# A change to a kernel

A Trainium2 kernel in Tile. Each change is traced through the code before it is run; then its result is given, and at the end why.

## The inputs

From the reference program:

~~~python
D_MODEL = 1024
BATCH = 1
SEQ = 1024
DEPTH = 2
EPS = 1e-6
ROPE_THETA = 10000.0
MASK_VALUE = -1e30
DN_HEADS = 4
DN_DK = 128
DN_DV = 128
DN_CONV = 4
DN_CHUNK = 64
SC_CHANNELS = 512
SC_CONV = 3
HG_HEADS = 4
HG_DK = 128
HG_DV = 128
HG_CHUNK = 64
SWA_PATTERNS = ((128, 1), (512, 4), (2048, 16))
SWA_HEADS = 4
SWA_DH = 128
FFN_HIDDEN = -(-8 * D_MODEL // (3 * 256)) * 256
DN_W = DN_HEADS * DN_DK
DN_VW = DN_HEADS * DN_DV
AB_SPLITS = (2 * DN_W + DN_VW, DN_VW, DN_HEADS, DN_HEADS, SC_CHANNELS, SC_CHANNELS, SC_CHANNELS)
AB_IN = sum(AB_SPLITS)
AB_OUT = DN_VW + SC_CHANNELS
HG_W = HG_HEADS * HG_DK
HG_VW = HG_HEADS * HG_DV
SWA_W = len(SWA_PATTERNS) * SWA_HEADS * SWA_DH
CD_SPLITS = (HG_W, HG_W, HG_VW, HG_VW, SWA_W, SWA_W, SWA_W)
CD_IN = sum(CD_SPLITS)
CD_OUT = HG_VW + SWA_HEADS * SWA_DH
N_EVEN = (DEPTH + 1) // 2
N_ODD = DEPTH // 2
kernel_name = 'hybrid_deltanet_shortconv_hgrn2_dilated_swa'
_drawn_inputs = setup_inputs
def setup_inputs(seed: int = 0) -> dict:
    key = jax.random.key(seed)
    keys = iter(jax.random.split(key, 24))
    f32 = jnp.float32
    def dense(shape, fan_in):
        return jax.random.normal(next(keys), shape, f32) * (fan_in ** -0.5)
    def gain(shape):
        return 1.0 + 0.02 * jax.random.normal(next(keys), shape, f32)
    x = jax.random.normal(next(keys), (BATCH, SEQ, D_MODEL), f32)
    norm_mix_g = gain((DEPTH, D_MODEL))
    norm_ffn_g = gain((DEPTH, D_MODEL))
    norm_final_g = gain((D_MODEL,))
    ab_w_in = dense((N_EVEN, D_MODEL, AB_IN), D_MODEL)
    dn_conv_w = dense((N_EVEN, DN_CONV, 2 * DN_W + DN_VW), DN_CONV)
    dn_a_log = jnp.log(jax.random.uniform(next(keys), (N_EVEN, DN_HEADS), f32, 1.0, 16.0))
    dt = jnp.exp(jax.random.uniform(next(keys), (N_EVEN, DN_HEADS), f32, math.log(1e-3), math.log(1e-1)))
    dn_dt_bias = dt + jnp.log(-jnp.expm1(-dt))
    dn_norm_g = gain((N_EVEN, DN_DV))
    sc_conv_w = dense((N_EVEN, SC_CONV, SC_CHANNELS), SC_CONV)
    ab_w_out = dense((N_EVEN, AB_OUT, D_MODEL), AB_OUT)
    cd_w_in = dense((N_ODD, D_MODEL, CD_IN), D_MODEL)
    hg_lower_bounds = 0.1 * jax.random.normal(next(keys), (N_ODD, HG_W), f32)
    hg_norm_g = gain((N_ODD, HG_DV))
    cd_w_out = dense((N_ODD, CD_OUT, D_MODEL), CD_OUT)
    ffn_w_gate = dense((DEPTH, D_MODEL, FFN_HIDDEN), D_MODEL)
    ffn_w_up = dense((DEPTH, D_MODEL, FFN_HIDDEN), D_MODEL)
    ffn_w_down = dense((DEPTH, FFN_HIDDEN, D_MODEL), FFN_HIDDEN)
    return {'x': x, 'norm_mix_g': norm_mix_g, 'norm_ffn_g': norm_ffn_g, 'norm_final_g': norm_final_g,
            'ab_w_in': ab_w_in, 'dn_conv_w': dn_conv_w, 'dn_a_log': dn_a_log, 'dn_dt_bias': dn_dt_bias,
            'dn_norm_g': dn_norm_g, 'sc_conv_w': sc_conv_w, 'ab_w_out': ab_w_out,
            'cd_w_in': cd_w_in, 'hg_lower_bounds': hg_lower_bounds, 'hg_norm_g': hg_norm_g,
            'cd_w_out': cd_w_out, 'ffn_w_gate': ffn_w_gate, 'ffn_w_up': ffn_w_up, 'ffn_w_down': ffn_w_down}
def setup_inputs(seed=0):
    import zlib
    import numpy as np
    out = dict(_drawn_inputs(seed))
    spreads = {}
    factors = {'norm_ffn_g': 3.262, 'norm_final_g': 2.998, 'dn_norm_g': 7.178, 'hg_norm_g': 8.0}
    for name, (base, spread) in spreads.items():
        noise = np.random.default_rng([zlib.crc32(name.encode()), seed]).standard_normal(out[name].shape)
        drawn = base * np.exp(spread * noise) if base else spread * noise
        out[name] = jnp.asarray(drawn.astype(out[name].dtype))
    for name, factor in factors.items():
        out[name] = (out[name] * factor).astype(out[name].dtype)
    return out
~~~

## The kernel

This version passes the check below. Parts that the changes do not touch are left out, as marked.

~~~python
from contextlib import ExitStack
import numpy as np
import concourse.bass as bass
import concourse.tile as tile
from concourse import mybir
from concourse._compat import with_exitstack
F32 = mybir.dt.float32
F32R = mybir.dt.float32r
I32 = mybir.dt.int32
AF = mybir.ActivationFunctionType
ALU = mybir.AluOpType
PSUM = bass.MemoryType.PSUM
DRAM = bass.MemoryType.DRAM
MULT, ADD, SUB, MAX, MIN = ALU.mult, ALU.add, ALU.subtract, ALU.max, ALU.min
P = 128
T_LEN = 1024
DM = 1024
KT = DM // P
NH = 2
HT = 512
# ... lines 21 to 28 left out
LV_SMALL = (1, 2, 4, 8, 16)
# ... lines 30 to 38 left out
def hybrid_trunk_kernel(ctx: ExitStack, tc: tile.TileContext, x_t, w_all, w_four, w_down, w_ba, vecs, c_f, c_i, c_rope, out):
    nc = tc.nc
    V, S, G, T = nc.vector, nc.scalar, nc.gpsimd, nc.tensor
# ... lines 42 to 50 left out
    ring = ctx.enter_context(pool("ring", side="right"))
    const = ctx.enter_context(pool("const", side="right"))
    ps = ctx.enter_context(pool("ps", space=PSUM))
    dr = ctx.enter_context(pool("dr", space=DRAM))
    cf = const.tile([P, C_RM], F32, name="cf")
    ci = const.tile([P, 5, 32], I32, name="ci")
    vec = const.tile([P, R_END], F32, name="vec")
    ident = cf[:, C_ID:C_ID + P]
    tri = cf[:, C_TRI:C_TRI + P]
    dmask = cf[:, C_DM:C_DM + P]
    dia32 = cf[:, C_DIA:C_DIA + 32]
    sel16 = cf[:16, C_SEL:C_SEL + 8]
    swam = cf[:, C_SWA:C_SWA + 256]
    swam2 = cf[:, C_SW2:C_SW2 + P]
# ... lines 65 to 71 left out
    def psg():
        return ps.tile([P, HT], F32, tag="g", name="psg", bufs=2)
    def psu():
        return ps.tile([P, HT], F32, tag="u", name="psu", bufs=3)
    def psm():
        return ps.tile([P, HT], F32, tag="m", name="psm", bufs=3)
# ... lines 78 to 81 left out
        return ring.tile([P, 2, DM], F32R, tag="w", name="w", bufs=4)
# ... lines 83 to 86 left out
            raw = ring.tile([P, DM], F32, tag="raw", name="raw", bufs=2)
# ... lines 88 to 109 left out
    class Trunk:
        def __init__(self, es):
            self.hp = es.enter_context(pool("trunk", side="right"))
            self.short = es.enter_context(ExitStack())
            self.p = self.short.enter_context(pool("tmp", side="right"))
            self.h = {}
            self.acc, self.sq = {}, {}
# ... lines 117 to 166 left out
        def scale(self, half, row, pb, ks=range(KT)):
# ... lines 168 to 188 left out
    class Up:
        def __init__(self, layer, left):
            self.layer, self.left, self.n = layer, left, 0
            self.hid = dr.tile([NH, NF, P, HT], F32, name=f"hid{layer}")
            self.units = {f: {} for f in range(NF)}
            self.x, self.y, self.z, self.u2, self.g1, self.c22 = {}, {}, {}, {}, {}, {}
            self.snaps = self.right = None
            self.loads = 0
        def raw(self, kind, f, spare=False):
            t = self.left.tile([P, DM], F32, tag="spare", name="raw", bufs=1) if spare else \
                ring.tile([P, DM], F32, tag="raw", name="raw", bufs=2)
# ... lines 200 to 410 left out
    def down(layer, hid, tr, hx, hr, src, step, after):
        slots = {}
# ... lines 413 to 415 left out
            raw = ring.tile([P, DM], F32, tag="raw", name="raw", bufs=2)
# ... lines 417 to 446 left out
        for half in range(NH):
# ... lines 448 to 460 left out
            for d in range(4, KT):
# ... lines 462 to 470 left out
                o = psu() if d % 2 else psm()
                part(o, range(NF))
                finish(half, d, o)
    def out_proj(name, cat_d, tr, src, order, half, hp):
# ... lines 475 to 482 left out
        for d0 in range(0, KT, 2):
            w = wload((name, d0), (name, d0 + 1))
            for i in range(2):
                o = proj(wk(w, i), qs, order, psg() if i else psu())
                h = tr.at(half, d0 + i)
                V.tensor_tensor(h, h, o, op=ADD)
                tr.piece(half, d0 + i)
                tr.save(half, d0 + i, hd[2 * layer][half])
                yield
    def mixer_ab(hn, rb, hp, close):
# ... lines 493 to 501 left out
        with ExitStack() as es:
            keep = hp
            fil = es.enter_context(pool("fil", side="right"))
            def b4(ap):
                return ap[:, None, :].to_broadcast([P, 8, 4])
# ... lines 507 to 513 left out
            def scalars():
                with ExitStack() as e2:
                    bp = e2.enter_context(pool("bap", side="right"))
                    ba = bp.tile([P, 8, 8], F32, name="ba")
                    sel = psm()
                    for half in range(NH):
                        o = psu()
                        for k in range(KT):
                            for j in range(2):
                                T.matmul(o[:16, :], wba[:, k, :], hk(hn[half], j, k),
# ... lines 524 to 526 left out
                        for tt in range(4):
                            T.matmul(sel[:, half * 32 + tt * 8:half * 32 + tt * 8 + 8], bat[:, tt * P:(tt + 1) * P],
# ... lines 529 to 532 left out
                    S.activation(t1, t1, AF.Exp, scale=-1.0)
                    V.tensor_scalar(t1, t1, 1.0, None, op0=ADD)
                    V.reciprocal(sca["beta"], t1)
                    V.tensor_tensor(t1, ba[:, :, 4:8], b4(vec[:, R_ADT + 4:R_ADT + 8]), op=ADD)
                    V.tensor_scalar(t2, t1, 0.0, None, op0=MAX)
                    V.scalar_tensor_tensor(t1, t1, 0.0, t2, op0=MIN, op1=SUB)
                    S.activation(t1, t1, AF.Exp)
                    V.tensor_scalar(t3, t1, 2.0, None, op0=ADD)
# ... lines 541 to 544 left out
                    for n in (15, 13, 11, 9, 7, 5, 3):
                        V.scalar_tensor_tensor(t4, t4, 1.0 / n, t3, op0=ADD, op1=MULT)
                    V.scalar_tensor_tensor(t4, t4, 1.0, t1, op0=ADD, op1=MULT)
                    V.scalar_tensor_tensor(t4, t4, 2.0, t2, op0=MULT, op1=ADD)
                    S.activation(na, vec[:, R_ADT:R_ADT + 4], AF.Exp)
                    V.scalar_tensor_tensor(sca["g"], t4, -1.0, b4(na), op0=MULT, op1=MULT)
                    o = psm()
                    g2 = sca["g"].rearrange("p c h -> p (c h)")
                    T.matmul(o[:, 0:32], tri, g2, start=True, stop=True)
                    T.matmul(o[:, 32:64], ones, g2, start=True, stop=True)
# ... lines 555 to 557 left out
                    o = psm()
                    T.transpose(o[:32, 0:P], sca["gc"].rearrange("p c h -> p (c h)"), ident)
# ... lines 560 to 563 left out
                    S.activation(t1, sca["gc"], AF.Exp)
# ... lines 565 to 567 left out
                    S.activation(sca["cu"], t2, AF.Exp)
                    S.activation(sca["gt"], sca["gl"], AF.Exp)
            def z_gate(h, half, w):
# ... lines 571 to 574 left out
                S.activation(th, sz, AF.Tanh, scale=0.5)
                V.scalar_tensor_tensor(sz, th, 1.0, sz, op0=ADD, op1=MULT)
                V.tensor_scalar(sz, sz, 0.5, None, op0=MULT)
                dma(scr_z[half, :, h, :], sz)
            def short_conv():
                for hh in range(2):
                    wb = wload(("abg", 2 * hh), ("abg", 2 * hh + 1))
                    for i in range(2):
# ... lines 583 to 586 left out
                        for half in range(NH):
# ... lines 588 to 594 left out
                            for j in range(3):
# ... lines 596 to 599 left out
                                else:
                                    V.scalar_tensor_tensor(a, src, wj, a, op0=MULT, op1=ADD)
# ... lines 602 to 606 left out
            with ExitStack() as ea:
# ... lines 608 to 610 left out
                def conv_silu(h, which, w, half, carry, d):
# ... lines 612 to 622 left out
                    for j in range(4):
# ... lines 624 to 627 left out
                        else:
                            V.scalar_tensor_tensor(a, src, wj, a, op0=MULT, op1=ADD)
                    th = at("cth", p=fp)
                    S.activation(th, a, AF.Tanh, scale=0.5)
                    V.scalar_tensor_tensor(d, th, 1.0, a, op0=ADD, op1=MULT)
                def chunk_mats(h, half, kk, v):
# ... lines 634 to 636 left out
                    for i, (src, at0) in enumerate(((kk[:, 0, :], 0), (v, P), (kk[:, 1, :], None))):
                        o = psm()
                        for c in range(4):
                            T.transpose(o[:, c * P:(c + 1) * P], src[:, c * P:(c + 1) * P], ident)
                        if at0 is not None:
                            S.copy(cx[:, :, at0:at0 + P], o.rearrange("p (c d) -> p c d", c=4))
                        if at0 != P:
                            q2 = at("sqr")
                            for c in range(4):
                                S.activation(q2[:, c * P:(c + 1) * P], o[:, c * P:(c + 1) * P], AF.Square,
                                             accum_out=n8[:, i * 2 + c:i * 2 + c + 1])
                    V.tensor_scalar(n8, n8, 4 * EPS, None, op0=ADD)
# ... lines 649 to 656 left out
                    dma(bc, scr_d[h:h + 1, c0:c0 + 4, :].to_broadcast([P, 4, P]))
                    dm = at("dm", (4, P))
                    for c in range(4):
                        V.scalar_tensor_tensor(dm[:, c, :], bc[:, c, :], sca["gc"][:, c0 + c, h:h + 1],
                                               dmask, op0=SUB, op1=MIN)
                    S.activation(dm, dm, AF.Exp)
                    eg = at("eg", (4, P))
                    S.activation(eg, bc, AF.Exp)
                    V.tensor_tensor(cx[:, :, 3 * P:4 * P], kk[:, 1, :].rearrange("p (c t) -> p c t", c=4), eg, op=MULT)
                    nn = at("nn", (4, P))
                    for c2 in range(2):
                        o = psm()
                        for i in range(2):
                            c = c2 * 2 + i
                            T.matmul(o[:, i * 256:(i + 1) * 256].rearrange("p (a t) -> p a t", a=2),
                                     kk[:, 0, c * P:(c + 1) * P], kk[:, :, c * P:(c + 1) * P], start=True, stop=True)
# ... lines 673 to 680 left out
                    yield
                    o = psm()
                    for c in range(4):
                        T.transpose(o[:, c * P:(c + 1) * P], nn[:, c, :], ident)
                    V.tensor_tensor(cx[:, :, 4 * P:], o.rearrange("p (c s) -> p c s", c=4)[:, :, 0:96],
                                    bk[:, :, None].to_broadcast([P, 4, 96]), op=MULT)
                    dma(scr_c[c0:c0 + 4, :, h, :].rearrange("c p e -> p c e"), cx)
                for h in range(4):
                    wqk, wvz = first if h == 0 else (wload(("ab", h), ("ab", 4 + h)), wload(("ab", 8 + h), ("ab", 12 + h)))
                    carry = at("carry", (3, 3), p=fp)
                    for half in range(NH):
                        kk = at("kq", (2, HT), 3, fp)
                        v = at("vch", p=fp)
                        conv_silu(h, 0, wk(wqk, 0), half, carry, kk[:, 1, :])
                        conv_silu(h, 1, wk(wqk, 1), half, carry, kk[:, 0, :])
                        conv_silu(h, 2, wk(wvz, 0), half, carry, v)
                        z_gate(h, half, wk(wvz, 1))
                        if h == 0 and half == 0:
                            held = (kk, v)
                            continue
                        if h == 0:
                            scalars()
                            late = chunk_mats(0, 0, *held)
                            next(late)
                        nxt = chunk_mats(h, half, kk, v)
                        next(late, None)
                        next(nxt)
                        late = nxt
                next(late, None)
            front.close()
            with ExitStack() as eb:
# ... lines 712 to 722 left out
                o = psm()
                T.transpose(o[:32, 0:P], sca["bk"].rearrange("p c h -> p (c h)"), ident)
# ... lines 725 to 727 left out
                V.tensor_tensor(m, m, bkb[:, None, :].to_broadcast([P, 32, 32]), op=MULT)
                G.memset(y, 0.0)
                G.memset(y.rearrange("p a b -> p (a b)")[:, 0:1024:33], 1.0)
                for j in range(31, 0, -1):
                    w = 32 - j
                    tv = tp[:, 0:j * w].rearrange("p (i c) -> p i c", i=j)
                    V.tensor_tensor(tv, m[:, 0:j, j:j + 1].to_broadcast([P, j, w]),
                                    y[:, j:j + 1, j:32].to_broadcast([P, j, w]), op=MULT)
# ... lines 736 to 741 left out
                for i in range(2):
                    yt = bp.tile([P, 4, P], F32, name=f"yt{i}")
                    G.memset(yt, 0.0)
                    yts.append(yt)
                    x64 = bp.tile([64, 4, 64], F32, name=f"x64{i}")
                    G.memset(x64, 0.0)
                    x64s.append(x64)
                V.tensor_tensor(sca["c2"], sca["c2"], sca["rk"], op=MULT)
                V.tensor_tensor(sca["cu"], sca["cu"], sca["rk"], op=MULT)
                def hb(ap):
                    return ap[:, :, None].to_broadcast([P, 4, P])
# ... lines 753 to 757 left out
                def levels(c):
# ... lines 759 to 769 left out
                    lv = psm()
                    z1 = bt("z1", [4, 32])
                    for h in range(4):
                        for r in (0, 64):
                            T.matmul(lv[r:r + 32, h * 32:(h + 1) * 32], al[r + 32:r + 64, h, r:r + 32],
# ... lines 775 to 777 left out
                    for h in range(4):
                        for r in (0, 64):
                            T.matmul(lv[r:r + 32, P + h * 32:P + (h + 1) * 32], xd[r:r + 32, e0 + h, :],
# ... lines 781 to 787 left out
                    for h in range(4):
                        T.matmul(lv[0:64, 256 + h * 64:256 + (h + 1) * 64], al[64:128, h, 0:64],
                                 yt[64:128, h, 64:128], start=True, stop=True)
                    S.copy(z2, lv[0:64, 256:512].rearrange("p (h t) -> p h t", h=4))
                    lw = psm()
                    for h in range(4):
                        T.matmul(lw[0:64, h * 64:(h + 1) * 64], x64[:, h, :], z2[:, h, :], start=True, stop=True)
# ... lines 795 to 798 left out
                    if c:
                        y2 = bt("y2", bufs=1)
                        V.tensor_tensor(y2, yt, hb(sca["c2"][:, c, :]), op=MULT)
                        o = psm()
                        for h in range(4):
                            T.matmul(o[:, h * P:(h + 1) * P], cx[:, h, 0:P], y2[:, h, :], start=True, stop=True)
                        wts[c] = bt("wt")
                        S.copy(wts[c], v4(o))
                def recur(c):
                    cx, sp_ = cxs[c], sts[c]
                    pu = psm()
                    for h in range(4):
                        T.matmul(pu[:, h * P:(h + 1) * P], ys[c][:, h, :], cx[:, h, P:2 * P], start=True, stop=c == 0)
                        if c:
                            T.matmul(pu[:, h * P:(h + 1) * P], wts[c][:, h, :], sp_[:, h, :], start=False, stop=True)
# ... lines 814 to 817 left out
                    S.copy(u, v4(pu))
                    if c < 7:
                        p2 = psm()
                        for h in range(4):
                            T.matmul(p2[:, h * P:(h + 1) * P], cx[:, h, 0:P], u2[:, h, :], start=True, stop=True)
                        sn = sts[c + 1] = bt("st")
                        if c:
                            for h in range(4):
                                V.scalar_tensor_tensor(sn[:, h, :], sp_[:, h, :], sca["gt"][:, c, h:h + 1],
                                                       p2[:, h * P:(h + 1) * P], op0=MULT, op1=ADD)
                        else:
                            V.tensor_copy(sn, v4(p2))
                    po = psm()
                    for h in range(4):
                        if c:
                            T.matmul(po[:, h * P:(h + 1) * P], cx[:, h, 3 * P:4 * P], sp_[:, h, :],
                                     start=True, stop=False)
                        T.matmul(po[:, h * P:(h + 1) * P], cx[:, h, 2 * P:3 * P], u[:, h, :], start=c == 0, stop=True)
                    os_ = os_all[c] = bt("os")
                    V.tensor_copy(os_, v4(po))
                    oq = bt("oq", bufs=1)
                    S.activation(oq, v4(po), AF.Square)
                    ss = us[c] = bt("ss", [4])
                    V.tensor_reduce(ss, oq, axis=mybir.AxisListType.X, op=ADD)
                def gated(c):
                    half, cc = divmod(c, 4)
# ... lines 844 to 847 left out
                    V.tensor_scalar(ss, ss, 1.0 / P, EPS, op0=MULT, op1=ADD)
# ... lines 849 to 852 left out
                    V.tensor_tensor(dg, ident[:, None, :].to_broadcast([P, 4, P]), hb(rr), op=MULT)
                    o = psm()
                    for h in range(4):
                        T.matmul(o[:, h * P:(h + 1) * P], os_all[c][:, h, :], dg[:, h, :], start=True, stop=True)
# ... lines 857 to 870 left out
    def mixer_cd(hn, hp, second, close):
# ... lines 872 to 875 left out
        SCALE = P ** -0.5
        with ExitStack() as es:
            def tl(tag, shape=(HT,), bufs=1):
                return wp.tile([P] + list(shape), F32, tag=tag, name=tag, bufs=bufs)
            def hl(tag, shape=(HT,), bufs=1):
                return hp.tile([P] + list(shape), F32, tag=tag, name=tag, bufs=bufs)
            def c4(ap):
                return ap.rearrange("p (c t) -> p c t", c=4)
            def v_rows(w, tick, dst, tts=range(8)):
                v = [u.rearrange("p z (k e) -> p z k e", k=KH) for u in w]
                for tt in tts:
                    half, j = divmod(tt, 4)
                    o = psu()
                    t = slice(j * P, (j + 1) * P)
# ... lines 890 to 893 left out
            lb, omlb = hl("lb", (4,)), hl("omlb", (4,))
            es2 = hl("lbe", (8,))
# ... lines 896 to 898 left out
            S.activation(e, e, AF.Exp)
# ... lines 900 to 902 left out
            V.tensor_scalar(omlb, lb, -1.0, 1.0, op0=MULT, op1=ADD)
            rmask = hl("rmask")
            dma(rmask, c_f[:, C_RM:C_END])
            attn = hl("attn", (4, P))
            G.memset(attn, 0.0)
            st, carry = hl("st", (3, P)), hl("carry", (P,))
            vts, raws = {}, {}
            def hgrn_v(pair, w, tick, tts=range(8)):
                def put(tt, o):
                    half, j = divmod(tt, 4)
                    if j == 0:
                        vts[pair, half] = hl(f"vt{half}", (4, 256))
                    S.copy(vts[pair, half][:, j, :], o)
# ... lines 916 to 919 left out
                return wload(("cd", 8 + pair * 2), ("cd", 9 + pair * 2))
            def hgrn_fq(h, w, tick, halves=range(NH)):
                for half in halves:
                    b, q = raws[h, half] = hl("b", bufs=3), hl("q", bufs=3)
                    o = proj(wk(w, 0), hn[half])
                    with tc.high_priority(offset=200):
# ... lines 926 to 935 stand in the diff
                kk = hl("kk", bufs=2)
                t = hl("t", bufs=1)
                S.activation(t, b, AF.Exp, scale=-1.0)
                V.tensor_scalar(b, t, 1.0, None, op0=ADD)
                V.reciprocal(b, b)
# ... lines 941 to 956 stand in the diff
                    bb, kb, qb = v4(b), v4(kk), v4(q)
                    m = hl("m", bufs=3)
                    mb = v4(m)
                    ref = bb[:, :, 0, bs - 1:bs].to_broadcast([P, n, bs])
                    V.tensor_tensor(mb[:, :, 1, :], bb[:, :, 1, :], ref, op=SUB)
                    if bs > 1:
                        V.tensor_tensor(mb[:, :, 0, :], ref, bb[:, :, 0, :], op=SUB)
                        S.activation(m, m, AF.Exp)
                        V.tensor_tensor(mb[:, :, 0, :], mb[:, :, 0, :], kb[:, :, 0, :], op=MULT)
                    else:
# ... lines 967 to 998 stand in the diff
                V.tensor_tensor(q, q, t, op=MULT)
                ebl = hl("ebl", (4,), 2)
                V.tensor_copy(ebl, c4(t)[:, :, P - 1])
                V.tensor_tensor(b3, b3[:, :, P - 1:P].to_broadcast([P, 4, P]), b3, op=SUB)
# ... lines 1003 to 1008 stand in the diff
                    T.transpose(o[:, c * P:(c + 1) * P], kk[:, c * P:(c + 1) * P], ident)
                S.copy(kt, c4(o))
                yield
                vt = vts[h // 2, half]
                hv = slice(h % 2 * P, h % 2 * P + P)
                last = half == NH - 1
                o = psg()
                for c in range(4 - last):
                    T.matmul(o[:, c * P:(c + 1) * P], kt[:, c, :], vt[:, c, hv], start=True, stop=True)
                before = [states.get(h)] + [st[:, c, :] for c in range(3)]
                for c in range(4 - last):
# ... lines 1020 to 1026 left out
                    else:
                        V.scalar_tensor_tensor(d, before[c], ebl[:, c:c + 1], oc, op0=MULT, op1=ADD)
                yield
                po = psg()
                for c in range(4):
                    T.matmul(po[:, c * P:(c + 1) * P], attn[:, c, :], vt[:, c, hv],
                             start=True, stop=before[c] is None)
                    if before[c] is not None:
                        T.matmul(po[:, c * P:(c + 1) * P], q[:, c * P:(c + 1) * P], before[c],
                                 start=False, stop=True)
                os_ = hl("e4", (4, P), 3)
                V.tensor_copy(os_, c4(po))
                oq = hl("e4", (4, P), 3)
                S.activation(oq, c4(po), AF.Square)
                ss = hl("ss", (4,), 2)
                V.tensor_reduce(ss, oq, axis=mybir.AxisListType.X, op=ADD)
                V.tensor_scalar(ss, ss, 1.0 / P, 4 * EPS, op0=MULT, op1=ADD)
                rr = hl("rr", (4,), 2)
                G.tensor_tensor(rr, ss, mhalf[:, 0:4], op=ALU.pow)
                dg = hl("e4", (4, P), 3)
                V.tensor_tensor(dg, ident[:, None, :].to_broadcast([P, 4, P]),
                                rr[:, :, None].to_broadcast([P, 4, P]), op=MULT)
                yield
                yield
                o = psg()
                for c in range(4):
                    T.matmul(o[:, c * P:(c + 1) * P], os_[:, c, :], dg[:, c, :], start=True, stop=True)
                go = hl("e4", (4, P), 3)
                V.tensor_scalar(go, c4(o), vec[:, R_HGG:R_HGG + 1], 0.5, op0=MULT, op1=MULT)
                dma(scr_g[half, h].rearrange("p (c t) -> p c t", c=4), go)
                yield
            def hgrn_gates():
                ws = [wload(("cd", 12 + 2 * i), ("cd", 13 + 2 * i)) for i in range(2)]
                for half in range(NH):
                    for h in range(4):
                        oc = hl("e4", bufs=3)
                        dma(oc, scr_g[half, h])
                        xg = hl("e4", bufs=3)
                        S.activation(xg, proj(wk(ws[h // 2], h % 2), hn[half]), AF.Tanh, scale=0.5)
                        V.scalar_tensor_tensor(xg, xg, 1.0, oc, op0=ADD, op1=MULT)
                        dma(catd[half][h], xg)
                        yield
            def in_order(p, half, ap):
                if p == 0:
                    return ap[:, half * HT:(half + 1) * HT]
                if p == 1:
                    return ap.rearrange("p (r i) -> p i r", r=4)[:, half * P:(half + 1) * P, :]
                return ap.rearrange("p (r i) -> p i r", r=16)[:, half * 32:(half + 1) * 32, :]
# ... lines 1075 to 1081 stand in the diff
                v_rows(wload(("cd", n), ("cd", n + 1)), tick, put)
            def swa_qk(h, p, tick):
                w = wload(("cd", 16 + p * 4 + h), ("cd", 28 + p * 4 + h))
                r = (None, 4, 16)[p]
                qk = [tl("q", (T_LEN,), 2), tl("k", (T_LEN,), 2)]
                for half in range(NH):
                    s = slice(half * HT, (half + 1) * HT)
                    for i, z in enumerate(qk):
                        o = proj(wk(w, i), hn[half])
                        sw = tl("sw", bufs=2)
                        S.copy(sw[0:64], o[64:128])
                        S.copy(sw[64:128], o[0:64])
                        d = in_order(p, half, z)
                        V.tensor_tensor(sw, sw, rope[:, 1, s], op=MULT)
                        V.tensor_tensor(o, o, rope[:, 0, s], op=MULT)
                        if p:
                            o, sw = (y.rearrange("p (i r) -> p i r", r=r) for y in (o, sw))
                        V.tensor_tensor(d, o, sw, op=ADD)
                        tick(1)
                return qk
            def values(h, p):
                vp = tl("vp", (8, P), 2)
                sv = scr_v[h // 2][p][:, h % 2 * P:h % 2 * P + P]
                if p == 0:
                    dma(vp, sv.rearrange("(j i) d -> i j d", i=P))
                elif p == 1:
                    s4 = sv.rearrange("(b i r) d -> i b r d", b=2, r=4)
                    v4 = vp.rearrange("i (r b) d -> i b r d", b=2)
                    for b in range(2):
                        dma(v4[:, b], s4[:, b])
                else:
                    s4 = sv.rearrange("(i j e) d -> e i j d", j=8, e=2)
# ... lines 1114 to 1149 stand in the diff
                        for b in range(2):
                            dma(d4[:, b, 2 * g:2 * g + 2, 0:w], o4[:, b, :, 0:w])
                    else:
# ... lines 1153 to 1181 stand in the diff
                    a = tl(f"cm{p}", (4, 132))
                    dma(a[:, :, 0:P + 2],
                        scr_o[h, p, g * HT:(g + 1) * HT].rearrange("(j i) d -> i j d", i=P)[:, :, 0:P + 2])
                    t.append(a)
                mx, dn, w3, tmp = tl("mx", (4,)), tl("dn", (4,)), tl("w3", (3, 4)), tl("tmp4", (4,))
                V.tensor_tensor(mx, t[0][:, :, P], t[1][:, :, P], op=MIN)
                V.tensor_tensor(mx, mx, t[2][:, :, P], op=MIN)
                for p in range(3):
                    V.tensor_tensor(w3[:, p, :], t[p][:, :, P], mx, op=SUB)
                S.activation(w3, w3, AF.Exp, scale=-1.0)
                for p in range(3):
                    d = dn if p == 0 else tmp
                    V.tensor_tensor(d, w3[:, p, :], t[p][:, :, P + 1], op=MULT)
                    if p:
                        V.tensor_tensor(dn, dn, tmp, op=ADD)
                V.reciprocal(tmp, dn)
                for p in range(3):
                    V.tensor_tensor(w3[:, p, :], w3[:, p, :], tmp, op=MULT)
                    V.tensor_tensor(t[p][:, :, 0:P], t[p][:, :, 0:P],
                                    w3[:, p, :, None].to_broadcast([P, 4, P]), op=MULT)
                    if p:
                        V.tensor_tensor(t[0][:, :, 0:P], t[0][:, :, 0:P], t[p][:, :, 0:P], op=ADD)
                def out():
                    o = psm()
                    for j in range(4):
                        T.transpose(o[:, j * P:(j + 1) * P], t[0][:, j, 0:P], ident)
                    go = tl("cm0", (4, 132))
                    S.copy(go[:, :, 0:P], c4(o))
                    dma(catd[g][4 + h].rearrange("p (c t) -> p c t", c=4), go[:, :, 0:P])
                return out
            done_c, have_c, have_v = [0], [0], [0]
            def chain():
                states = {}
                for u in range(8):
                    h, half = divmod(u, 2)
                    while have_c[0] <= h or have_v[0] <= h // 2:
# ... lines 1218 to 1238 stand in the diff
                    have_c[0] += 1
                if have_v[0] < 2 and done_c[0] >= 4 * have_v[0]:
                    hgrn_v(have_v[0], hgrn_vw(have_v[0]), tick)
                    have_v[0] += 1
            wf, wv = hgrn_w(0), hgrn_vw(0)
            for half in range(NH):
                hgrn_fq(0, wf, tick, (half,))
                if half == 0:
# ... lines 1247 to 1249 left out
                    rope = tl("rope", (2, T_LEN))
                    dma(rope, c_rope)
                hgrn_v(0, wv, tick, range(half * 4, half * 4 + 4))
            have_c[0] = have_v[0] = 1
            for pair in range(2):
                for p in (1, 2, 0):
                    swa_v(pair, p, tick)
                    feed_hgrn()
# ... lines 1258 to 1274 stand in the diff
    hp = mes.enter_context(pool("mix"))
    dma(vec, vecs)
    tr.begin(0, x_t[0], (0,))
    first = [wload(("ab", 0))]
    tr.load(0, x_t[0], range(1, 4))
    first += [wload(("ab", 4))]
# ... lines 1281 to 1283 left out
    ring.tile([P, 24], F32, name="pad")
# ... lines 1285 to 1287 left out
    dma(ci, c_i)
    hn, rb = [], []
    for half in range(NH):
        hn.append([quarter(), quarter()])
        for d in range(KT):
            x, g = tr.at(half, d), vec[:, R_MIX + d:R_MIX + d + 1]
            hi, lo = hk(hn[half], 0, d), hk(hn[half], 1, d)
            S.activation(hi, x, AF.Copy, scale=g)
            V.scalar_tensor_tensor(lo, x, g, hi.bitcast(F32), op0=MULT, op1=SUB)
            tr.piece(half, d, V)
        rb.append(hp.tile([P, HT], F32, name=f"rb{half}"))
        S.copy(rb[half], tr.spread(tr.rms(half)))
    residual = x_t
    def finish(half, dg):
        pb = tr.spread(dg)
        for k in range(KT):
            tr.scale(half, R_FIN, pb, (k,))
            if k % 2:
                dma(out[half, k - 1:k + 1].rearrange("k p t -> p k t"), tr.h[half][k // KH][:, k % KH - 1:k % KH + 1, :])
    def gain(half, d, cols=ALL):
        h = tr.at(half, d)[:, cols]
        S.activation(h, h, AF.Copy, scale=vec[:, R_FIN + d:R_FIN + d + 1])
    def scaled(half, cols, pb):
        for a, b in ((0, 4), (4, 6), (6, 8)):
            h = tr.h[half][a // KH][:, a % KH:a % KH + b - a, cols]
            V.tensor_tensor(h, h, pb[:, None, :].to_broadcast([P, b - a, pb.shape[1]]), op=MULT)
            dma(out[half, a:b, :, cols].rearrange("k p t -> p k t"), h)
    for layer in range(2):
        if layer == 0:
            mixer_ab(hn, rb, hp, es.close)
        else:
# ... lines 1319 to 1321 left out
            mixer_cd(hn, hp, lambda: hn.append(tr.norm(1, R_MIX + KT, dg1)), es.close)
# ... lines 1323 to 1325 left out
        for half in range(NH):
            steps = out_proj(("abo", "cdo")[layer], cat[layer][half], tr, residual[half],
                             (4, 5, 6, 7, 0, 1, 2, 3), half, hp)
            for d, _ in enumerate(steps):
# ... lines 1330 to 1341 left out
        nxt = []
        with ExitStack() as fes:
# ... lines 1344 to 1347 left out
            def after(half, d, cols):
# ... lines 1349 to 1352 left out
                elif half == 1:
                    gain(half, d, cols)
            def step(half, i):
                if half == 1 and i == 1:
                    nxt.append(tr.rms(0))
                if half == 1 and i == NF // 2 - 1:
                    if layer == 0:
                        nxt.append(tr.norm(0, R_MIX + KT, nxt.pop()))
                    else:
                        finish(0, nxt.pop())
            down(layer, up.hid, tr, hx, hr, hd[2 * layer], step, after)
        hes.close()
        hn, residual = nxt, hd[1]
    es.close()
def shape_constants():
# ... lines 1368 to 1380 left out
    ci = np.zeros((P, 5, 32), np.int32)
    s, t = (i % 32)[:, None], np.arange(32)[None, :]
    for n, b in enumerate(LV_SMALL):
        ci[:, n, :] = (s // (2 * b) == t // (2 * b)) & (s % (2 * b) < b) & (t % (2 * b) >= b)
# ... lines 1385 to 1390 left out
    return [cf, ci, rope]
def laid_out(i):
# ... lines 1393 to 1399 left out
    blocks = [cols(ab[:, :2048], 16), cols(ab[:, 2056:], 12), cols(i["ab_w_out"][0], 8),
              cd, cols(i["cd_w_out"][0], 8)]
    for layer in range(2):
        blocks += [cols(i["ffn_w_gate"][layer], NF), cols(i["ffn_w_up"][layer], NF)]
    w_all = np.concatenate(blocks, axis=0)
# ... lines 1405 to 1415 left out
    vecs = np.concatenate([rows.T, np.broadcast_to(adt, (P, 8))], axis=1)
    return [x_t, w_all, w_four, w_down, w_ba, np.ascontiguousarray(vecs)] + shape_constants()
def kernel(**inputs):
    import concourse.bacc as _bacc
    import concourse.tile as _tile
    from concourse.bass_utils import run_bass_kernel_spmd as _run
    nc = _bacc.Bacc("TRN2", target_bir_lowering=False, num_devices=1)
    arrays, args = {}, []
    for i, a in enumerate(laid_out({k: np.asarray(v) for k, v in inputs.items()})):
        arrays[f"in_{i}_dram"] = a
        args.append(nc.dram_tensor(f"in_{i}_dram", a.shape, mybir.dt.from_np(a.dtype), kind="ExternalInput").ap())
    args.append(nc.dram_tensor("out_0_dram", (NH, KT, P, HT), F32, kind="ExternalOutput").ap())
# ... lines 1428 to 1432 left out
~~~

## The check

Each version is built for the chip and then run in the instruction-level simulator with its race detector on. The run must end, and the outputs must be finite and agree with the reference within bounds. A version can fail by a data race, a semaphore race, a deadlock, NaN or inf, wrong values, a read of memory that it has not written, or a refusal by the build. The simulator fills memory that was never written with NaN and refuses most reads of bytes that still belong to an earlier tile. Tile gives a tile its slot at its first write; tiles of one tag take their slots in the order in which the code first writes them, while other ready work may be reordered; a deadlock over slots is found when the kernel is built.

## Change 1, to the kernel above

~~~diff
--- before.py
+++ after.py
@@ -926,10 +926,9 @@
                         V.tensor_scalar(b, o, -44.0, None, op0=MAX)
                     tick(1)
                     o = proj(wk(w, 1), hn[half])
-                    t = hl("tq")
-                    S.activation(t, o, AF.Tanh, scale=0.5)
+                    S.activation(q, o, AF.Tanh, scale=0.5)
                     with tc.high_priority(offset=200):
-                        V.scalar_tensor_tensor(q, t, 1.0, o, op0=ADD, op1=MULT)
+                        V.scalar_tensor_tensor(q, q, 1.0, o, op0=ADD, op1=MULT)
                     tick(1)
             def hgrn(h, half, states):
                 b, q = raws[h, half]
@@ -941,16 +940,7 @@
                 V.scalar_tensor_tensor(kk, t, omlb[:, h:h + 1], b, op0=MULT, op1=MULT)
                 S.activation(t, b, AF.Ln, scale=omlb[:, h:h + 1], bias=lb[:, h:h + 1])
                 V.tensor_tensor_scan(b, rmask, t, 0.0, op0=MULT, op1=ADD)
-                yield
-                ac = hl("ac", (4, 32))
-                od = psg()
-                for c in range(4):
-                    for r in range(4):
-                        z = slice(c * P + r * 32, c * P + (r + 1) * 32)
-                        T.matmul(od[r * 32:(r + 1) * 32, c * 32:(c + 1) * 32], kk[:, z], q[:, z],
-                                 start=True, stop=True, tile_position=(0, r * 32))
-                V.tensor_tensor(ac, c4(od[:, 0:P]), dia32[:, None, :].to_broadcast([P, 4, 32]), op=MULT)
-                for lev, bs in enumerate(LV_SMALL + (32, 64)):
+                def decayed(bs):
                     n = HT // (2 * bs)
                     def v4(ap):
                         return ap.rearrange("p (n a j) -> p n a j", a=2, j=bs)
@@ -967,32 +957,49 @@
                         S.activation(mb[:, :, 1, :], mb[:, :, 1, :], AF.Exp)
                         G.tensor_copy(mb[:, :, 0, :], kb[:, :, 0, :])
                     V.tensor_tensor(mb[:, :, 1, :], mb[:, :, 1, :], qb[:, :, 1, :], op=MULT)
-                    yield
-                    od = psg()
+                    return m
+                def blocks(od, a, x):
                     for c in range(4):
-                        if bs == 64:
-                            T.matmul(od[0:64, c * 64:(c + 1) * 64], m[:, c * P:c * P + 64],
-                                     m[:, c * P + 64:(c + 1) * P], start=True, stop=True)
-                        elif bs == 32:
-                            for r in (0, 64):
-                                T.matmul(od[r:r + 32, c * 32:(c + 1) * 32], m[:, c * P + r:c * P + r + 32],
-                                         m[:, c * P + r + 32:c * P + r + 64], start=True, stop=True,
-                                         tile_position=(0, r))
-                        else:
-                            for r in range(4):
-                                z = slice(c * P + r * 32, c * P + (r + 1) * 32)
-                                T.matmul(od[r * 32:(r + 1) * 32, c * 32:(c + 1) * 32], m[:, z], m[:, z],
-                                         start=True, stop=True, tile_position=(0, r * 32))
-                    if bs == 64:
-                        S.copy(attn[0:64, :, 64:128], c4(od[0:64, 0:256]))
-                    elif bs == 32:
-                        for r in (0, 64):
-                            S.copy(attn[r:r + 32, :, r + 32:r + 64], c4(od[r:r + 32, 0:P]))
-                    else:
-                        V.copy_predicated(ac, ci[:, lev, None, :].to_broadcast([P, 4, 32]), c4(od[:, 0:P]))
+                        for r in range(4):
+                            z = slice(c * P + r * 32, c * P + (r + 1) * 32)
+                            T.matmul(od[r * 32:(r + 1) * 32, c * 32:(c + 1) * 32], a[:, z], x[:, z],
+                                     start=True, stop=True, tile_position=(0, r * 32))
+                def take(lev, od):
+                    V.copy_predicated(ac, ci[:, lev, None, :].to_broadcast([P, 4, 32]), c4(od))
+                ms = [decayed(1), decayed(2)]
+                yield
+                yield
+                ac = hl("ac", (4, 32))
+                od = psg()
+                blocks(od[:, 0:P], kk, q)
+                for i in range(2):
+                    blocks(od[:, (i + 1) * P:(i + 2) * P], ms[i], ms[i])
+                V.tensor_tensor(ac, c4(od[:, 0:P]), dia32[:, None, :].to_broadcast([P, 4, 32]), op=MULT)
+                for i in range(2):
+                    take(i, od[:, (i + 1) * P:(i + 2) * P])
+                ms = [decayed(4), decayed(8)]
+                yield
+                od = psg()
+                for i in range(2):
+                    blocks(od[:, i * P:(i + 1) * P], ms[i], ms[i])
+                for i in range(2):
+                    take(i + 2, od[:, i * P:(i + 1) * P])
+                ms = [decayed(16), decayed(32)]
+                yield
+                od = psg()
+                blocks(od[:, 0:P], ms[0], ms[0])
+                m = ms[1]
+                for c in range(4):
+                    for r in (0, 64):
+                        T.matmul(od[r:r + 32, P + c * 32:P + (c + 1) * 32], m[:, c * P + r:c * P + r + 32],
+                                 m[:, c * P + r + 32:c * P + r + 64], start=True, stop=True, tile_position=(0, r))
+                take(4, od[:, 0:P])
+                for r in (0, 64):
+                    S.copy(attn[r:r + 32, :, r + 32:r + 64], c4(od[r:r + 32, P:2 * P]))
                 for r in range(4):
                     z = slice(r * 32, (r + 1) * 32)
                     G.tensor_copy(attn[z, :, z], ac[z])
+                m = decayed(64)
                 b3 = c4(b)
                 t = hl("t", bufs=1)
                 S.activation(t, b, AF.Exp)
@@ -1003,6 +1010,11 @@
                 S.activation(b, b, AF.Exp)
                 V.tensor_tensor(kk, kk, b, op=MULT)
                 yield
+                od = psg()
+                for c in range(4):
+                    T.matmul(od[0:64, c * 64:(c + 1) * 64], m[:, c * P:c * P + 64],
+                             m[:, c * P + 64:(c + 1) * P], start=True, stop=True)
+                S.copy(attn[0:64, :, 64:128], c4(od[0:64, 0:256]))
                 kt = hl("e4", (4, P), 3)
                 o = psg()
                 for c in range(4):
@@ -1075,7 +1087,7 @@
             def swa_v(pair, p, tick):
                 sv = scr_v[pair][p]
                 def put(tt, o):
-                    vs = tl("vs", (256,), 2)
+                    vs = tl("sw", bufs=2)[:, 0:256]
                     S.copy(vs, o)
                     dma(sv[tt * P:(tt + 1) * P, :], vs)
                 n = 40 + p * 4 + pair * 2
@@ -1114,36 +1126,56 @@
                     for e in range(2):
                         dma(vp[e * 64:(e + 1) * 64], s4[e])
                 return vp
-            def attend(h, p, q, k, vp):
-                prevs = [(p == 0 and j > 0) or (p == 1 and j % 2 == 1) for j in range(8)]
-                sc = {}
-                def scores(j):
-                    n = 1 + prevs[j]
+            class Attend:
+                def __init__(self, h, p, q, k, vp):
+                    self.h, self.p, self.q, self.k, self.vp = h, p, q, k, vp
+                    self.tiles = [1 + ((p == 0 and j > 0) or (p == 1 and j % 2 == 1)) for j in range(8)]
+                    self.sc, self.pt, self.ols, self.po = {}, {}, {}, None
+                def blocks(self, n):
+                    a = 0
+                    for j in (2 * n, 2 * n + 1):
+                        m = self.tiles[j]
+                        yield j, j % 4, m, slice(a, a + m * P)
+                        a += m * P
+                def scores(self, n):
+                    if n % 2 == 0:
+                        self.ols[n // 2] = tl("ol", (4, 132), 2)
+                    ol = self.ols[n // 2]
                     o = psm()
-                    T.matmul(o[:, 0:n * P], q[:, j * P:(j + 1) * P], k[:, (j - n + 1) * P:(j + 1) * P],
-                             start=True, stop=True)
-                    s = sc[j] = tl("sc", (256,), 3)
-                    mk = swam2 if p == 2 else (swam if n == 2 else swam[:, P:])
-                    nm = ols[j // 4][:, j % 4, P:P + 1]
-                    V.tensor_tensor_reduce(s[:, 0:n * P], o[:, 0:n * P], mk, -SCALE, 3e38, ADD, MIN, nm)
-                    S.activation(s[:, 0:n * P], s[:, 0:n * P], AF.Exp, scale=-1.0, bias=nm,
-                                 accum_out=ols[j // 4][:, j % 4, P + 1:P + 2])
-                def finish_pv(j, pt):
-                    n = 1 + prevs[j]
-                    g, jj = divmod(j, 4)
-                    if jj == 0:
-                        pos[g] = psm()
-                    po = pos[g]
-                    for i in range(n):
-                        T.matmul(po[:, jj * P:(jj + 1) * P], pt[:, i * P:(i + 1) * P],
-                                 vp[:, j - n + 1 + i, :], start=i == 0, stop=i == n - 1)
-                    if jj < 3:
+                    for j, jj, m, z in self.blocks(n):
+                        T.matmul(o[:, z], self.q[:, j * P:(j + 1) * P], self.k[:, (j - m + 1) * P:(j + 1) * P],
+                                 start=True, stop=True)
+                    s = self.sc[n] = tl("sc", bufs=2)
+                    for j, jj, m, z in self.blocks(n):
+                        mk = swam2 if self.p == 2 else (swam if m == 2 else swam[:, P:])
+                        nm = ol[:, jj, P:P + 1]
+                        V.tensor_tensor_reduce(s[:, z], o[:, z], mk, -SCALE, 3e38, ADD, MIN, nm)
+                        S.activation(s[:, z], s[:, z], AF.Exp, scale=-1.0, bias=nm, accum_out=ol[:, jj, P + 1:P + 2])
+                def flip(self, n):
+                    s = self.sc.pop(n)
+                    o = psm()
+                    for j, jj, m, z in self.blocks(n):
+                        for i in range(z.start, z.stop, P):
+                            T.transpose(o[:, i:i + P], s[:, i:i + P], ident)
+                    pt = self.pt[n] = tl("pt", bufs=2)
+                    (V.tensor_copy if n % 2 else S.copy)(pt[:, 0:z.stop], o[:, 0:z.stop])
+                def outputs(self, n):
+                    pt = self.pt.pop(n)
+                    if n % 2 == 0:
+                        self.po = psm()
+                    po = self.po
+                    for j, jj, m, z in self.blocks(n):
+                        for i in range(m):
+                            T.matmul(po[:, jj * P:(jj + 1) * P], pt[:, z.start + i * P:z.start + (i + 1) * P],
+                                     self.vp[:, j - m + 1 + i, :], start=i == 0, stop=i == m - 1)
+                    if n % 2 == 0:
                         return
-                    ol = ols[g]
+                    h, p, g = self.h, self.p, n // 2
+                    ol = self.ols[g]
                     S.copy(ol[:, :, 0:P], po.rearrange("p (j d) -> p j d", j=4))
                     w = P + 2
                     if p == 0:
-                        late.append(combine(h, g, ol))
+                        late.append([2, combine(h, g, ol)])
                     elif p == 1:
                         o4 = ol.rearrange("i (r b) d -> i b r d", b=2)
                         d4 = scr_o[h, 0].rearrange("(b i r) d -> i b r d", b=2, r=4)
@@ -1153,29 +1185,6 @@
                         d4 = scr_o[h, 1].rearrange("(i j e) d -> e i j d", j=8, e=2)
                         for e in range(2):
                             dma(d4[e, :, 4 * g:4 * g + 4, 0:w], ol[e * 64:(e + 1) * 64, :, 0:w])
-                ols, pos, pt, late = [tl("ol", (4, 132), 2)], {}, None, []
-                scores(0)
-                for j in range(8):
-                    n = 1 + prevs[j]
-                    if j == 3:
-                        ols.append(tl("ol", (4, 132), 2))
-                    if j < 7:
-                        scores(j + 1)
-                    o = psm()
-                    for i in range(n):
-                        T.transpose(o[:, i * P:(i + 1) * P], sc[j][:, i * P:(i + 1) * P], ident)
-                    if j:
-                        finish_pv(j - 1, pt)
-                    pt = tl("pt", (256,), 2)
-                    (V.tensor_copy if j % 2 else S.copy)(pt[:, 0:n * P], o[:, 0:n * P])
-                    if late and j == 6:
-                        late.pop()()
-                    yield
-                finish_pv(7, pt)
-                if late:
-                    yield
-                    yield
-                    late.pop()()
             def combine(h, g, ol):
                 t = [ol]
                 for p in range(2):
@@ -1218,21 +1227,39 @@
                         yield
                     yield from hgrn(h, half, states)
                     done_c[0] = u + 1
-            ready = []
-            def windows():
+            ready, late = [], []
+            def local():
+                line = [None, None]
                 while True:
+                    nxt = None
                     if ready:
-                        yield from attend(*ready.pop(0))
-                    else:
-                        yield
-            hg_chain, win = chain(), windows()
-            acc = [0.0, 0.0]
+                        a, n = ready[0]
+                        nxt = (a, n)
+                        ready[0][1] += 1
+                        if n == 3:
+                            ready.pop(0)
+                    if nxt:
+                        nxt[0].scores(nxt[1])
+                    if line[1]:
+                        line[1][0].flip(line[1][1])
+                    if line[0]:
+                        line[0][0].outputs(line[0][1])
+                    for x in late:
+                        x[0] -= 1
+                    if late and late[0][0] < 0:
+                        late.pop(0)[1]()
+                    line = [line[1], nxt]
+                    busy[0] = any(line) or bool(late)
+                    yield
+            busy = [False]
+            hg_chain, loc = chain(), local()
+            acc = [0.0]
             def tick(cost):
-                for i, (g, rate) in enumerate(((hg_chain, 1.3), (win, 2.0))):
-                    acc[i] += cost * rate
-                    while acc[i] >= 1:
-                        acc[i] -= 1
-                        next(g, None)
+                acc[0] += cost
+                if acc[0] >= 1:
+                    acc[0] -= 1
+                    next(loc)
+                    next(hg_chain, None)
             def feed_hgrn():
                 if have_c[0] < 4 and done_c[0] >= 2 * have_c[0] - 1:
                     hgrn_fq(have_c[0], hgrn_w(have_c[0]), tick)
@@ -1258,17 +1285,15 @@
                     for hh in range(2):
                         h = pair * 2 + hh
                         q, k = swa_qk(h, p, tick)
-                        ready.append((h, p, q, k, values(h, p)))
+                        ready.append([Attend(h, p, q, k, values(h, p)), 0])
                         feed_hgrn()
             gates = hgrn_gates()
             while done_c[0] < 8:
                 next(hg_chain, None)
             for _ in gates:
                 tick(1)
-            while ready:
-                next(win)
-            for _ in range(8):
-                next(win)
+            while ready or busy[0]:
+                next(loc)
     es = ExitStack()
     tr = Trunk(es)
     mes = ExitStack()
~~~

### Trace

1. Hunks in order.
 - hgrn_fq: tag `tq` goes; tanh is written into `q`.
 - hgrn: level loop becomes `decayed`, `blocks`, `take`; two or three products share one `psg()` bank; `m` (3 slots) is held in pairs; level 64 moves past a yield.
 - swa_v: `vs` becomes `tl("sw", bufs=2)[:, 0:256]`.
 - attend becomes class `Attend`: two tiles per step, `sc` and `pt` of 512 columns with 2 slots, `ol` 2 slots, `psm()` banks.
 - windows becomes `local()`, a three-stage line with a `late` list; `tick` takes one step of each generator.
 - tail: drains with `while ready or busy[0]`.

2. hgrn_fq. `S.activation(q, o, AF.Tanh, scale=0.5)` is the first write of `q`, then `V.scalar_tensor_tensor(q, q, 1.0, o, ...)` gives (tanh+1)·o in place. Only one input is PSUM, which the Trainium skill's PSUM page allows. Same value as before; closed.

3. hgrn, slots of `m`. Writes run m1, m2, m4, m8, m16, m32, m64 over 3 slots. m4 takes the third; m8 takes m1's, whose matmuls were written earlier; m16 takes m2's, m32 m4's, m64 m8's. Every reader of the outgoing tile precedes the incoming one in code, so no slot waits on later work.

4. hgrn, banks. `od` is 512 columns; `blocks` writes 0:128, 128:256, 256:384, each matmul a whole group with `start=True, stop=True`. Starting a later group clears bits, not data, by the Trainium skill's PSUM page, and nothing accumulates here. `c4(od[:, 0:P])` gives [P,4,32], matching `ac` and `ci[:, lev]` with lev 0..4. Level 32 writes partitions 0:32 and 64:96 of columns 128:256, and the copies read exactly these. `m = decayed(64)` precedes `V.tensor_tensor(q, q, t, ...)` and the rewrite of `b`, so it sees the old values. `ac` is bound before `take` runs. Correct.

5. swa_v: `sw` tiles are [P,512]; 256 columns are written by `S.copy` and stored. The `sw` write that reuses its slot waits for that store, which needs nothing later. Closed.

6. Attend, shapes. p=0, n=0: m=1 and 2, slices 0:128 and 128:384; n≥1: 0:256 and 256:512. p=1: 384 columns; p=2: 256. All fit 512, and `pt[:, 0:z.stop]` copies only what `flip` wrote. Masks are 256 or 128 wide as m demands. `sc` pair: written at step k, read at k+1, reused at k+2. Fine.

7. Chain supply: could `while done_c[0] < 8` spin for ever? A unit now yields 2+1+1+1+1+1+2+1 = 10 times at one per tick, against 14 at 1.3 per tick before (10.8 ticks). The chain is no slower per tick of cost 1. The tick cost inside `v_rows` is in left-out lines; no failure is shown here.

8. `ol` slots across windows. Question: is each `ol` finished with, in code order, before the third one is first written? Let A be a p=0 window with `scores(0)` at step s. One step does scores of the new pair, flip of the previous, outputs of the one before.
 - s: A.ols[0] first written (`nm` by `V.tensor_tensor_reduce`).
 - s+2: A.ols[1] first written.
 - s+3: `outputs(1)` copies into A.ols[0] and runs `late.append([2, combine(h, g, ol)])`. `combine` sets `t = [ol]` and returns `out`, which will read `t[0]`. The loop then makes the count 1.
 - s+4: count 0; `late[0][0] < 0` is false.
 - s+5: count -1, `out()` is called and emits `T.transpose(o[:, j * P:(j + 1) * P], t[0][:, j, 0:P], ident)`.
 If a window B follows at once, its `scores(0)` runs at s+4 and writes B.ols[0], a third tile on 2 slots. A.ols[0] is freed only after transposes emitted at s+5, and A.ols[1] only after the `out` at s+7.

9. Does B follow at once? Heads run in pairs: A (first head, p=0) is appended, then `swa_qk` of the second head makes `tick(1)` four times, giving A steps 0 to 3; B is appended and the next tick is s+4, with `ready` holding B. Only a firing `feed_hgrn` between A's append and that `swa_qk` would spread them. In pair 1 at p=0, with `have_c` 4 and `have_v` 2, neither branch can fire. `have_c` must reach 4 by the end, or the drain loop spins; by 10-step units it gets there well before. An older backlog would only keep B directly behind A. So the pattern occurs.

10. Could the scheduler bring `out()` forward past the blocked write? Its transposes depend on nothing of B, so reordering would be possible but for their destination `o = psm()`. Tag `m` tiles in code order: s+4: scores(B,0), flip(A,3), po for outputs(A,2); s+5: scores(B,1), flip(B,0), then `out`'s `o`. Tiles of one tag are first written in code order, so `out`'s `o` must come after that of `flip(B,0)`. That flip transposes `s` of (B,0), written by the same `V.tensor_tensor_reduce(s[:, z], ..., nm)` that waits for an `ol` slot. The cycle: reduce of (B,0) needs A.ols[0]; that needs `out`'s transposes; these need `flip(B,0)` to start its tile; the flip needs the reduce. The build's slot allocation finds no way through.

11. Remaining places. In the removed `attend`, the first `out` ran at j = 6 and the second after two yields at the end, both before the next window's `ols`; that ordering left with the block. The final drain covers `late` through `busy[0]`, so no output is lost there.

12. Weighing: the hgrn regrouping and the two-tile layout hold. The `ol` slots with the delayed `out()` form a closed wait through tag `m`, on any schedule, seen when the kernel is built and ahead of any numeric check. The forecast is a deadlock over slots.

Verdict before the run: it deadlocks (chance of passing: 5 in 100).

### Result

The version deadlocked.

~~~text
DeadlockException: Deadlock detected!
Tile ol_12598 (needed by I-12603, InstCustomDveAnt from kernel.py::1152) is waiting for a slot of tag 'ol' (without tag= or offset=, a tile's tag is its name) of pool 'swa' (bufs=2); all of that tag's slots are held by ol_12349, ol_12434.
Tile cm1_13067 (needed by I-13068, InstDMACopy from kernel.py::1192) is waiting for a slot of tag 'cm1' (without tag= or offset=, a tile's tag is its name) of pool 'swa' (bufs=1); all of that tag's slots are held by cm1_12873.
Tile vp_13784 (needed by I-13785, InstDMACopy from kernel.py::1123) is waiting for a slot of tag 'vp' (without tag= or offset=, a tile's tag is its name) of pool 'swa' (bufs=2); all of that tag's slots are held by vp_12533, vp_13556.
Tile q_13569 (needed by I-13601, InstTensorTensor from kernel.py::1111) is waiting for a slot of tag 'q' (without tag= or offset=, a tile's tag is its name) of pool 'swa' (bufs=2); all of that tag's slots are held by q_12316, q_13343.
Tile k_13570 (needed by I-13641, InstTensorTensor from kernel.py::1111) is waiting for a slot of tag 'k' (without tag= or offset=, a tile's tag is its name) of pool 'swa' (bufs=2); all of that tag's slots are held by k_12317, k_13344.
Tile psu_13733 (needed by I-13734, InstMatmult from kernel.py::96) is waiting for a slot of tag 'u' of pool 'ps' (bufs=3); all of that tag's slots are held by psu_13571, psu_13611, psu_13664.
Tile sw_13689 (needed by I-13690, InstTensorCopy from kernel.py::1104) is waiting for a slot of tag 'sw' (without tag= or offset=, a tile's tag is its name) of pool 'swa' (bufs=2); all of that tag's slots are held by sw_13596, sw_13636.
Tile w_14161 (needed by I-14164, InstTensorCopy from kernel.py::79) is waiting for a slot of tag 'w' (without tag= or offset=, a tile's tag is its name) of pool 'ring' (bufs=4); all of that tag's slots are held by w_13564, w_13787, w_13792, w_14156.
[cut]
~~~

## Trying a fix

Steps 8 to 10 found it: ol_12598 is likely B.ols[0], and its holders ol_12349 and ol_12434 A.ols[0] and A.ols[1]. The other printed waits likely follow; the message is cut. Each `out()` must precede the `scores` that reuses its slot.

~~~diff
--- before.py
+++ after.py
@@ -1176,5 +1176,5 @@
                     w = P + 2
                     if p == 0:
-                        late.append([2, combine(h, g, ol)])
+                        late.append([0, combine(h, g, ol)])
                     elif p == 1:
                         o4 = ol.rearrange("i (r b) d -> i b r d", b=2)
@@ -1232,4 +1232,8 @@
                 line = [None, None]
                 while True:
+                    for x in late:
+                        x[0] -= 1
+                    if late and late[0][0] < 0:
+                        late.pop(0)[1]()
                     nxt = None
                     if ready:
@@ -1245,8 +1249,4 @@
                     if line[0]:
                         line[0][0].outputs(line[0][1])
-                    for x in late:
-                        x[0] -= 1
-                    if late and late[0][0] < 0:
-                        late.pop(0)[1]()
                     line = [line[1], nxt]
                     busy[0] = any(line) or bool(late)
~~~

`out()` for A.ols[0] now opens s+4, ahead of `scores(B,0)`; that for A.ols[1] opens s+6, ahead of `scores(B,2)`. Its `psm()` tile then follows only finished work. No slot or byte is added, and `busy[0]` still drains `late`. The risk is a second fault hidden by the deadlock, in values; slots of `sc`, `pt`, `q`, `k` and `vp` recount cleanly. Chance of passing: 86 in 100.

The patched version passed the check.

The run confirms that the patched order builds and passes; the patched version was not run on a chip. The patch cures the fault, giving up one of the two steps of delay. "Each `out()` must precede" is too strong: freeing `out()` from its queue in tag `m` would also break the circle. "Only finished work" is wrong at s+6: that tile follows `flip(B,0)`, which the first `out()` has already unblocked.

## Why change 1 failed

The deciding rule is the one stated with the check: Tile gives a slot at the first write, and tiles of one tag are first written in code order, so other ready work may move but a tag's queue may not. The removed `attend` was protected by its own order: it called each `out()` before it ended, and the next window took its `ols` after that.

On a chip. The build stops while the instructions are being ordered, so no program exists and nothing reaches a chip.

The trace in hindsight. The trace's forecast was right. Step 10 decided it by following `out()`'s `psm()` tile behind `flip(B,0)`; step 8's count of the third `ol` at s+4 against `out()` at s+5 holds, as does s+7 for the second. The patched version moves `out()` ahead of `scores`, so its pass fits the circle but does not test the tag `m` link alone.

Step 9 rested partly on a guess: whether B follows at once depends on the left-out ticks and on `have_c` reaching 4 in time; the message shows that a third `ol` did meet two held ones. If tile numbers rise in code order, `q_13343` and `q_13569` come from two calls of `swa_qk` after `ol_12598`, so the stop lies before pair 1 at p=0, the place that step 9 argued from. Step 7 left the tick cost inside `v_rows` open because its lines are left out; the passing run shows that the chain drains.

To carry over. When a change delays the last read of a rotating tile past the next user's first write, and no other slot of its tag can come free first, follow the delayed instruction's own output tile: if its tag also serves work that depends on that first write and whose tile comes earlier in the code, first writes in code order close a cycle.
